# A change to a kernel

A Trainium2 kernel in Tile. Each change is traced through the code before it is run; then its result is given, and at the end why.

## The inputs

From the reference program:

~~~python
D_MODEL = 1024
BATCH = 1
SEQ = 256
DEPTH = 2
DEC_BATCH = 1
DEC_SEQ = 1024
PAST_LEN = 512
GRID_W = 64
D_MIX = 2 * D_MODEL
A_INNER = D_MIX // 2
A_HEAD_DIM = 64
A_HEADS = A_INNER // A_HEAD_DIM
A_GROUPS = 4
A_HPG = A_HEADS // A_GROUPS
A_D_STATE = 128
A_GN = A_GROUPS * A_D_STATE
A_CONV = 4
A_CONV_CH = A_INNER + 2 * A_GN
A_CHUNK = 128
A_IN = A_INNER + A_CONV_CH + 2 * A_HEADS
B_CH = D_MIX // 2
B_CONV = 31
B_IN = 3 * B_CH
L0_IN = A_IN + B_IN
L0_OUT = A_INNER + B_CH
C_WIDTH = D_MIX
C_GROUPS = 16
C_GROUP_DIM = C_WIDTH // C_GROUPS
C_CHUNK = 128
L1_IN = 3 * C_WIDTH
ALPHA = (2 * DEPTH) ** 0.25
BETA = (8 * DEPTH) ** -0.25
LN_EPS = 1e-5
RMS_EPS = 1e-5
POS_BASE = 10000.0
kernel_name = "hybrid_ssd_conformer_gmlp_diffusion_step"
_first_inputs = setup_inputs
_narrow_inputs = setup_inputs
~~~

The reference program's inputs, by name, type and shape:

~~~text
x_prompt: float32 [1, 256, 1024]
x_sample: float32 [1, 1024, 1024]
state_ssd_fwd_l0: float32 [1, 16, 64, 128]
state_ssd_bwd_l0: float32 [1, 16, 64, 128]
c: float32 [1, 1024]
c_ctx: float32 [1024]
ada_w_l0: float32 [1024, 3072]
ada_b_l0: float32 [3072]
w_in_l0: float32 [1024, 6176]
a_conv_w_l0: float32 [4, 2048]
a_conv_b_l0: float32 [2048]
a_dt_bias_f_l0: float32 [16]
a_dt_bias_b_l0: float32 [16]
a_log_f_l0: float32 [16]
a_log_b_l0: float32 [16]
a_d_l0: float32 [16]
a_norm_w_l0: float32 [1024]
b_conv_w_l0: float32 [31, 1024]
b_conv_b_l0: float32 [1024]
b_ln_g_l0: float32 [1024]
b_ln_b_l0: float32 [1024]
w_out_l0: float32 [2048, 1024]
ln_g_l0: float32 [1024]
ln_b_l0: float32 [1024]
ada_w_l1: float32 [1024, 3072]
ada_b_l1: float32 [3072]
w_in_l1: float32 [1024, 6144]
c_ln_g_l1: float32 [2048]
c_ln_b_l1: float32 [2048]
c_ws_l1: float32 [16, 128, 128]
c_bs_l1: float32 [16, 128]
w_out_l1: float32 [2048, 1024]
ln_g_l1: float32 [1024]
ln_b_l1: float32 [1024]
~~~

## The kernel

This version passes the check below. Parts that the changes do not touch are left out, as marked.

~~~python
from contextlib import ExitStack
import concourse.bass as bass
import concourse.tile as tile
from concourse import mybir
F32 = mybir.dt.float32
F32R = mybir.dt.float32r
AF = mybir.ActivationFunctionType
ALU = mybir.AluOpType
MULT, ADD, SUB, MAX, MIN, POW = ALU.mult, ALU.add, ALU.subtract, ALU.max, ALU.min, ALU.pow
# ... lines 10 to 19 stand in the diff
    _o += _w
NCOLS = _o
NROWS = 80
class Steps:
# ... lines 24 to 40 left out
    def flush(self):
        while self.q:
            self.q.pop()[1]()
def build(tc, I, O):
    nc = tc.nc
    V, S, G, PE, SP = nc.vector, nc.scalar, nc.gpsimd, nc.tensor, nc.sync
    with ExitStack() as ctx:
        sb = ctx.enter_context(tc.tile_pool(name="sb", bufs=1))
        pp = ctx.enter_context(tc.tile_pool(name="pp", bufs=1, space=bass.MemoryType.PSUM))
        dr = ctx.enter_context(tc.tile_pool(name="dr", bufs=1, space=bass.MemoryType.DRAM))
        Rh = sb.tile([128, NT, 8, 128], F32R, name="Rh")
# ... lines 52 to 58 stand in the diff
        def dram(name, shape):
            return O[name] if name in O else dr.tile(shape, F32, name=name)
        zD = dram("zD", [NT, 128, 1024])
# ... lines 62 to 68 left out
        grD = dram("grD", [2, 2, 1024])
# ... lines 70 to 72 left out
        fo = [0]
        def falloc(n, at=None):
            if at is not None:
                return F[:, at:at + n]
            a = F[:, fo[0]:fo[0] + n]
            fo[0] += n
            assert fo[0] <= NF, fo[0]
            return a
        cols = falloc(NCOLS)
        def col(name, a=0, b=None):
            o, w = COLS[name]
            return cols[:, o + a:o + (a + 1 if b is None else b)]
        ident = col("ident", 0, 128)
        trif = col("trif", 0, 128)
        trib = col("trib", 0, 128)
        ones = col("ones", 0, 128)
        rows = falloc(NROWS)
        sc = falloc(16)
        mod0 = falloc(48)
        mod1 = falloc(48)
# ... lines 93 to 107 stand in the diff
        def tch(ap):
            return ap.rearrange("p (t c) -> p t c", c=128)
        def bc(ap, n):
            return ap.rearrange("p (a o) -> p a o", o=1).to_broadcast([ap.shape[0], ap.shape[1], n])
        def bcm(ap, n):
            return ap.rearrange("p (o a) -> p o a", o=1).to_broadcast([ap.shape[0], n, ap.shape[1]])
        def mm(out, a, b, st, sp):
            PE.matmul(out=out, lhsT=a, rhs=b, start=st, stop=sp)
# ... lines 116 to 126 left out
        pieces = []
        def ring3(i):
            return Wr[:, i % 3, :], Wr[:, 3 + i % 3, :]
        class WStream:
# ... lines 131 to 134 left out
            def load(self):
# ... lines 136 to 138 left out
                src, n, _ = pieces[i]
                SP.dma_start(out=raw[i % 2][:, 0:n], in_=src)
                self.loaded += 1
            def need(self, i):
                while self.split_n <= i and self.split_n < len(pieces):
                    j = self.split_n
                    while self.loaded <= j:
                        self.load()
                    src, n, slot = pieces[j]
                    h, l = slot()
                    r = raw[j % 2][:, 0:n]
                    S.activation(out=h[:, 0:n], in_=r, func=AF.Copy)
                    e = V if self.eng == "v" else G
                    e.tensor_tensor(out=l[:, 0:n], in0=r, in1=h[:, 0:n].bitcast(F32), op=SUB)
                    pieces[j] = (src, n, (h, l))
                    self.split_n += 1
                    while self.loaded < self.split_n + 2 and self.loaded < len(pieces):
                        self.load()
            def get(self, i):
                self.need(i)
                return pieces[i][2]
        W = WStream()
        def add_piece(src, n, slot):
            pieces.append((src, n, slot))
            return len(pieces) - 1
        SUBS = [(0, 2), (2, 4), (6, 4)]
        def cm_sub(bank, wp, s):
# ... lines 166 to 168 left out
            for k in range(8):
# ... lines 170 to 172 left out
                mm(out, a, rl, False, False)
                mm(out, b, rh, False, k == 7)
        def tm_tile(out, wps, t, w):
            for k in range(8):
                h, l = wps[k // 4]
                q = k % 4
                a, b = h[:, q * w:(q + 1) * w], l[:, q * w:(q + 1) * w]
                rh, rl = Rh[:, t, k, :], Rl[:, t, k, :]
                mm(out, rh, a, k == 0, False)
# ... lines 182 to 191 stand in the diff
                cm_sub(b, wp, s)
                evac(s, b)
                sd.tick(T256 if s == 0 else T512)
        def split_r(t, src, eng):
            rh = Rh[:, t].rearrange("p k c -> p (k c)")
            rl = Rl[:, t].rearrange("p k c -> p (k c)")
            S.activation(out=rh, in_=src, func=AF.Copy)
            eng.tensor_tensor(out=rl, in0=src, in1=rh.bitcast(F32), op=SUB)
        def transposes(dst, srcs):
            for i, s in enumerate(srcs):
                PE.transpose(dst[:, i * 128:(i + 1) * 128], s, ident)
        with tc.manual_schedule():
            X0 = sb.tile([128, XW], F32, tag="X", name="X0")
            def xa(o, n):
                return X0[:, o:o + n]
            SP.dma_start(out=cols, in_=I["cols"])
# ... lines 208 to 284 stand in the diff
            u2 = xa(0, 1326)
            us = [cin[0], cin[1], u2]
# ... lines 287 to 293 stand in the diff
                G.memset(u[:, 0:15], 0.0)
                G.memset(u[:, 271:286], 0.0)
                G.memset(u[:, 1310:1325], 0.0)
            USEG = [(15, 256), (286, 512), (798, 512)]
            def conv31_steps(m):
                u, aD, aP = us[m % 3], accD[m % 2], accP[m % 2]
                wc = lambda k: col("cw31", m * 31 + k)
                n = 1295
                nd = 31 - POOL_TAPS
                st = []
# ... lines 304 to 312 left out
                def fin():
                    V.tensor_tensor(out=aD[:, 0:n], in0=aD[:, 0:n], in1=aP[:, 0:n], op=ADD)
                    SP.dma_start(out=cD[m, :, 0:256], in_=aD[:, 0:256])
                    SP.dma_start(out=cD[m, :, 256:1280], in_=aD[:, 271:1295])
                pi = 0
                for k in range(nd):
                    st.append((1.0, d0 if k == 0 else (lambda k=k: dk(k))))
                    while pi < POOL_TAPS and (pi + 1) * nd <= (k + 1) * POOL_TAPS:
                        st.append((0.0, (lambda k=nd + pi, f=(pi == 0): pk(k, f))))
# ... lines 322 to 365 stand in the diff
                ta, tb = sum(w for w, _ in a) or 1, sum(w for w, _ in b) or 1
                out, ia, ib, ca, cb = [], 0, 0, 0.0, 0.0
                while ia < len(a) or ib < len(b):
                    if ib >= len(b) or (ia < len(a) and ca / ta <= cb / tb):
                        out.append(a[ia]); ca += a[ia][0]; ia += 1
# ... lines 371 to 383 stand in the diff
                    n = SUBS[s][1] * 128
                    S.activation(out=sig[s], in_=b[:, 0:n], func=AF.Sigmoid)
                def e_val(s, b):
                    o, n = USEG[s]
                    V.tensor_tensor(out=u[:, o:o + n], in0=b[:, 0:n], in1=sig[s], op=MULT)
                def e_gate(s, b):
                    n = SUBS[s][1] * 128
                    t = sgt[(m * 3 + s) % 3]
                    S.activation(out=t[:, 0:n], in_=b[:, 0:n], func=AF.Silu)
# ... lines 393 to 398 stand in the diff
            lxn = [xa(4096 + i * 1024, 1024) for i in range(2)]
            lmb = [xa(6144 + i * 1024, 1024) for i in range(2)]
            def ln_stats(banks):
# ... lines 402 to 411 left out
            def lnb_steps():
                st = []
                tmp = {}
                def ld(t):
                    SP.dma_start(out=lct[t % 2].rearrange("p (m c) -> p m c", c=128),
                                 in_=cD[:, :, t * 128:(t + 1) * 128].rearrange("m p c -> p m c"))
                    SP.dma_start(out=lsg[t % 2].rearrange("p (m c) -> p m c", c=128),
                                 in_=sgD[:, :, t * 128:(t + 1) * 128].rearrange("m p c -> p m c"))
                def a(t):
# ... lines 421 to 424 left out
                    bk = [sd_bank(), sd_bank()]
# ... lines 426 to 430 left out
                def b(t):
                    x = lxn[t % 2]
                    bk = [sd_bank(), sd_bank()]
# ... lines 434 to 436 left out
                    for m in range(8):
                        S.activation(out=o[:, m * 128:(m + 1) * 128], in_=bk[m // 4][:, (m % 4) * 128:(m % 4 + 1) * 128],
                                     func=AF.Silu, scale=col("blng", m), bias=col("blnb", m))
                    G.tensor_tensor(out=o, in0=o, in1=lsg[t % 2], op=MULT)
                    SP.dma_start(out=mBD[t], in_=o)
                    if t + 2 < NT:
                        ld(t + 2)
                for t in range(NT + 1):
                    if t < NT:
                        st.append((1.0, (lambda t=t: a(t))))
                    if t >= 1:
# ... lines 448 to 454 stand in the diff
            yt = [falloc(256) for _ in range(2)]
            dtr = falloc(80)
            dtw = [zsil[1][:, 0:80], zsil[1][:, 80:160]]
            assert fo[0] <= NF
# ... lines 459 to 469 stand in the diff
                dt, Ac, eA, wd, dec = dts[g % 2]
                x = dtr
                n, r = dtw
                V.tensor_scalar(out=n, in0=x, scalar1=-1.0, scalar2=None, op0=MULT)
                V.tensor_tensor(out=n, in0=n, in1=x, op=MIN)
                S.activation(out=n, in_=n, func=AF.Exp)
# ... lines 476 to 487 left out
                for d in range(2):
                    V.tensor_tensor(out=dA[:, d * 40:(d + 1) * 40].rearrange("p (c h) -> p c h", h=4),
                                    in0=dt[:, d * 40:(d + 1) * 40].rearrange("p (c h) -> p c h", h=4),
                                    in1=bcm(arow[:, d * 16 + 4 * g:d * 16 + 4 * g + 4], NT), op=MULT)
            def dt_chain2(g):
                dt, Ac, eA, wd, dec = dts[g % 2]
                dA = dtw[0]
                bk = sd_bank()
                mm(bk[:, 0:40], trif, dA[:, 0:40], True, True)
                mm(bk[:, 40:80], trib, dA[:, 40:80], True, True)
                mm(bk[:, 80:160], ones, dA, True, True)
# ... lines 499 to 515 stand in the diff
                    return slice(d * 40 + c * 4, d * 40 + c * 4 + 4)
                def h4(ap):
                    return ap.rearrange("p (h d) -> p h d", d=64)
                def tk(c):
                    return tok[:, c * 512:(c + 1) * 512]
                def prep(c):
                    o = coff(c)
                    bk = sd_bank()
                    transposes(bk, [x0[:, o:o + 128], x1[:, o:o + 128], Bm[:, o:o + 128]])
# ... lines 525 to 553 stand in the diff
                        SP.dma_start(out=a[:, d * 512:(d + 1) * 512],
# ... lines 555 to 622 stand in the diff
                        ab_load(c + 2)
                def scc(c):
                    y = yt[c % 2]
                    bk = sd_bank()
                    transposes(bk, [y[:, 0:128], y[:, 128:256]])
# ... lines 628 to 646 stand in the diff
                zp, b4 = wG[g]
                sd.begin(pend, 78.0 if g else 26.0)
                pend = []
                W.eng = "v"
                W.need(zp[1])
                W.need(zp[1] + 1)
                wps = [W.get(zp[0]), W.get(zp[1])]
                for t in range(NT):
# ... lines 655 to 662 stand in the diff
                    sd.tick(T256)
                dt_chain(g)
# ... lines 665 to 667 left out
                for j in range(4):
# ... lines 669 to 677 left out
                    def e_c(s, b, ib=ib):
                        o, n = [(2, 256), (260, 512), (772, 512)][s]
                        S.activation(out=ib[:, o:o + n], in_=b[:, 0:n], func=AF.Copy)
                    cm_block(b4[j], e_c)
                    w4 = lambda k: col("cw4", ch * 4 + k)
                    V.tensor_scalar(out=ob, in0=ib[:, 0:1282], scalar1=w4(0), scalar2=None, op0=MULT)
                    for k in (1, 2, 3):
                        V.scalar_tensor_tensor(out=ob, in0=ib[:, k:k + 1282], scalar=w4(k), in1=ob, op0=MULT, op1=ADD)
# ... lines 686 to 691 stand in the diff
                def ld(t):
                    SP.dma_start(out=rawt[t % 2], in_=mix[t])
                ld(0)
                ld(1)
                done = [0]
                def sp(t):
                    while done[0] <= t and done[0] < NT:
# ... lines 699 to 746 left out
            def out_second(mix, wl, ysrc, pre, fin, rawt, yrt, eng):
                sd.begin([], 1.0)
                def ld(t):
                    SP.dma_start(out=rawt[t % 2], in_=mix[t])
# ... lines 751 to 766 left out
                for t in range(NT):
                    sp(t + 1)
                    bk = [mm_bank(), mm_bank()]
# ... lines 770 to 799 left out
            def fin0(t, bk, y):
# ... lines 801 to 810 left out
                def late():
                    b2 = [sd_bank(), sd_bank()]
                    for h in range(2):
                        transposes(b2[h], [o[:, (4 * h + i) * 128:(4 * h + i + 1) * 128] for i in range(4)])
                    for k in range(8):
                        src = b2[k // 4][:, (k % 4) * 128:(k % 4 + 1) * 128]
                        dst = y[:, k * 128:(k + 1) * 128]
                        if k % 2:
                            S.activation(out=dst, in_=src, func=AF.Identity, scale=A1[:, 2 * k + r:2 * k + r + 1],
                                         bias=B1[:, 2 * k + r:2 * k + r + 1])
# ... lines 821 to 884 left out
            def mixg(g, s):
                t0, nt = SUBS[s]
                bk = sd_bank()
# ... lines 888 to 892 left out
            def norm_steps(g):
                st = []
# ... lines 895 to 903 left out
            for g in range(16):
                if 1 <= g < 15:
                    vload(g + 1)
                st = []
                if g < 15:
                    st = norm_steps(g + 1) + [(4.0, (lambda s=s: mixg(g + 1, s))) for s in range(3)]
                sd.begin(st, 26.0)
                s_ = st_[g % 2]
                def e_u(s, b):
# ... lines 913 to 920 left out
                    sl_ = s_[:, t0 * 128:(t0 + nt) * 128]
# ... lines 922 to 977 left out
def _layout(inp):
    import numpy as np
    f = lambda n: np.asarray(inp[n])
    A = {}
# ... lines 982 to 987 left out
    def cmb(w, s):
        return w[:, s:s + 128].reshape(8, 128, 128).transpose(1, 0, 2).reshape(128, 1024)
    def tmp2(w, idx):
        b = w[:, idx].reshape(2, 4, 128, len(idx)).transpose(0, 2, 1, 3)
        return b.reshape(2, 128, 4 * len(idx))
    w = f("w_in_l0")
    A["wB"] = np.stack([np.stack([cmb(w, o + 128 * m) for o in (4128, 3104, 5152)]) for m in range(8)])
    A["wA"] = np.stack([np.stack([cmb(w, 1024 + 256 * g), cmb(w, 1152 + 256 * g), cmb(w, 2048 + 128 * g), cmb(w, 2560 + 128 * g)])
                        for g in range(4)])
    A["wz"] = np.stack([tmp2(w, np.concatenate([np.arange(256 * g, 256 * g + 256), 3072 + 4 * g + np.arange(4),
# ... lines 998 to 1004 stand in the diff
    w1 = f("w_in_l1")
    A["wv"] = np.stack([tmp2(w1, 2048 + np.arange(256 * nb, 256 * nb + 256)) for nb in range(8)])
    A["wug"] = np.stack([np.stack([cmb(w1, 128 * g), cmb(w1, 4096 + 128 * g)]) for g in range(16)])
    A["cws"] = f("c_ws_l1").transpose(0, 2, 1)
    A["cbs"] = f("c_bs_l1").reshape(-1)
    A["clng"] = f("c_ln_g_l1")
    A["clnb"] = f("c_ln_b_l1")
    for n, k in (("lng0r", "ln_g_l0"), ("lnb0r", "ln_b_l0"), ("lng1r", "ln_g_l1"), ("lnb1r", "ln_b_l1")):
        A[n] = f(k)
    A["stf"] = f("state_ssd_fwd_l0")[0].reshape(1024, 128).T
    A["stb"] = f("state_ssd_bwd_l0")[0].reshape(1024, 128).T
    cond = np.stack([f("c_ctx"), f("c")[0]], 0)
    i = np.arange(128)
    parts = {
        "ident": np.eye(128, dtype=np.float32),
# ... lines 1020 to 1025 stand in the diff
        "cb4": pcol(f("a_conv_b_l0")), "normw": pcol(f("a_norm_w_l0")),
        "cw31": f("b_conv_w_l0").T.reshape(8, 128, 31).transpose(1, 0, 2).reshape(128, 248),
        "cb31": pcol(f("b_conv_b_l0")), "blng": pcol(f("b_ln_g_l0")), "blnb": pcol(f("b_ln_b_l0")),
        "lng0": pcol(f("ln_g_l0")), "lnb0": pcol(f("ln_b_l0")),
# ... lines 1030 to 1036 stand in the diff
    c = np.arange(64, dtype=np.float32)[:, None] * fr
    er = np.concatenate([np.sin(r), np.cos(r)], -1)
    ec = np.concatenate([np.sin(c), np.cos(c)], -1)
    A["posr_t"], A["posc_t"] = er, ec
    A["posr_c"] = er.T.reshape(4, 128, 16).transpose(1, 0, 2).reshape(128, 64)
    A["posc_c"] = ec.T.reshape(4, 128, 64).transpose(1, 0, 2).reshape(128, 256)
    return {k: np.ascontiguousarray(v) for k, v in A.items()}
_OUTS = {"yp": (256, 1024), "ys": (1024, 1024), "hf": (128, 1024), "hb": (128, 1024)}
def kernel(**inputs):
# ... lines 1046 to 1048 left out
    A = _layout(inputs)
    nc = bacc.Bacc("TRN2", target_bir_lowering=False, num_devices=1)
    I = {k: nc.dram_tensor("in_" + k, v.shape, mybir.dt.from_np(v.dtype), kind="ExternalInput").ap() for k, v in A.items()}
    O = {k: nc.dram_tensor("out_" + k, s, F32, kind="ExternalOutput").ap() for k, s in _OUTS.items()}
# ... lines 1053 to 1060 left out
~~~

## The check

Each version is built for the chip and then run in the instruction-level simulator with its race detector on. The run must end, and the outputs must be finite and agree with the reference within bounds. A version can fail by a data race, a semaphore race, a deadlock, NaN or inf, wrong values, a read of memory that it has not written, or a refusal by the build. The simulator fills memory that was never written with NaN and refuses most reads of bytes that still belong to an earlier tile. Tile gives a tile its slot at its first write; tiles of one tag take their slots in the order in which the code first writes them, while other ready work may be reordered; a deadlock over slots is found when the kernel is built.

## Change 1, to the kernel above

~~~diff
--- before.py
+++ after.py
@@ -10,10 +10,10 @@
 ALPHA = 4.0 ** 0.25
 EPS = 1e-5
 NT = 10
-POOL_TAPS = 8
+POOL_TAPS = 7
 COLS = {}
 _o = 0
-for _n, _w in [("ident", 128), ("trif", 128), ("trib", 128), ("ones", 128), ("cond", 16),
+for _n, _w in [("ident", 128), ("trif", 128), ("trib", 128), ("ones", 128), ("cond", 16), ("sel", 2),
                ("adab0", 24), ("adab1", 24), ("cw4", 64), ("cb4", 16), ("normw", 8),
                ("cw31", 248), ("cb31", 8), ("blng", 8), ("blnb", 8), ("lng0", 8), ("lnb0", 8)]:
     COLS[_n] = (_o, _w)
@@ -52,7 +52,8 @@
         Rl = sb.tile([128, NT, 8, 128], F32R, name="Rl")
         WS = 1056
         Wr = sb.tile([128, 6, WS], F32R, name="Wr")
-        NF = 16128
+        C4 = sb.tile([128, 8, 4], F32R, name="C4")
+        NF = 16096
         F = sb.tile([128, NF], F32, name="F")
         XW = 10240
         PS = [pp.tile([128, 512], F32, name=f"ps{i}") for i in range(8)]
@@ -93,15 +94,17 @@
         A1 = falloc(16)
         B1 = falloc(16)
         arow = falloc(32)
+        normh = falloc(8)
         mhalf = falloc(16)
         dts = [[falloc(80) for _ in range(5)] for _ in range(2)]
         raw = [falloc(WS) for _ in range(2)]
         FB = fo[0]
         mmi = [0]
+        nmm = [3]
         sdi = [0]
         def mm_bank():
             mmi[0] += 1
-            return PS[(mmi[0] - 1) % 4]
+            return PS[(mmi[0] - 1) % nmm[0]]
         def sd_bank():
             sdi[0] += 1
             return PS[4 + (sdi[0] - 1) % 4]
@@ -182,10 +185,10 @@
                 mm(out, rh, b, False, False)
                 mm(out, rl, a, False, k == 7)
         sd = Steps()
+        ada_at = {}
         T256, T512 = 2.6, 5.2
         def cm_block(pi, evac):
-            W.get(pi)
-            W.need(pi + 1)
+            W.need(pi + (2 if pi in ada_at else 1))
             wp = W.get(pi)
             for s in range(3):
                 b = mm_bank()
@@ -208,77 +211,109 @@
             S.dma_start(out=rows, in_=I["rows"].partition_broadcast(128))
             posr = falloc(64)
             posc = falloc(256)
+            V.memset(mhalf, -0.5)
+            V.tensor_scalar(out=normh, in0=col("normw", 0, 8), scalar1=0.5, scalar2=None, op0=MULT)
+            S.activation(out=arow, in_=rows[:, 32:64], func=AF.Exp)
+            V.tensor_scalar(out=arow, in0=arow, scalar1=-1.0, scalar2=None, op0=MULT)
+            S.activation(out=sc, in_=col("cond", 0, 16), func=AF.Silu)
+            sc2 = sc.rearrange("p (k r) -> p k r", r=2)
+            S.activation(out=C4[:, :, 0:2], in_=sc2, func=AF.Copy)
+            V.tensor_tensor(out=C4[:, :, 2:4], in0=sc2, in1=C4[:, :, 0:2].bitcast(F32), op=SUB)
             S.dma_start(out=posr, in_=I["posr_c"])
             S.dma_start(out=posc, in_=I["posc_c"])
-            gb = falloc(1024)
-            S.dma_start(out=gb[0:2], in_=I["adab_g"][0].partition_broadcast(2))
-            V.memset(mhalf, -0.5)
-            S.activation(out=sc, in_=col("cond", 0, 16), func=AF.Silu)
-            S.activation(out=arow, in_=rows[:, 32:64], func=AF.Exp)
-            V.tensor_scalar(out=arow, in0=arow, scalar1=-1.0, scalar2=None, op0=MULT)
-            gates = falloc(1024)
-            def ada_cols(layer, ct, rawt, bank):
-                for k in range(8):
-                    mm(bank[:, 2 * ct:2 * ct + 2], rawt[:, k * 128:(k + 1) * 128], sc[:, 2 * k:2 * k + 2], k == 0, k == 7)
-            def ada_gate(layer, ct, rawt, bank):
-                for k in range(8):
-                    mm(bank[0:2, (ct % 4) * 128:(ct % 4) * 128 + 128], sc[:, 2 * k:2 * k + 2], rawt[:, k * 128:(k + 1) * 128], k == 0, k == 7)
-            adaraw = [xa(i * 1024, 1024) for i in range(10)]
-            order = []
+            def ada_piece(pi, q, bank):
+                h, l = W.get(pi)
+                for kk in range(2):
+                    k = 2 * q + kk
+                    mm(bank[0:4, :], C4[:, k, :], h[:, kk * 512:(kk + 1) * 512], k == 0, False)
+                    mm(bank[0:4, :], C4[:, k, :], l[:, kk * 512:(kk + 1) * 512], False, k == 7)
+            def ada_rows(rowt, bank, layer, j):
+                SP.dma_start(out=rowt[4:5, :], in_=I["adab"][layer:layer + 1, j * 512:(j + 1) * 512])
+                V.tensor_copy(rowt[0:4, :], bank[0:4, :])
+            def ada_cols(rowt, bank, mod, j):
+                for c in range(4):
+                    mm(bank[:, 2 * c:2 * c + 2], rowt[0:5, c * 128:(c + 1) * 128], col("sel", 0, 2)[0:5], True, True)
+                V.tensor_copy(mod[:, 8 * j:8 * j + 8], bank[:, 0:8])
+            def ada_gate(rowt, bank, layer, j):
+                mm(bank[0:2, :], col("sel", 0, 2)[0:5], rowt[0:5, :], True, True)
+                V.tensor_copy(rowt[0:2, :], bank[0:2, :])
+                SP.dma_start(out=grD[layer, :, (j - 4) * 512:(j - 3) * 512], in_=rowt[0:2, :])
+            aord = (0, 2, 1, 3)
+            wa0 = {j: [add_piece(I["ada0"][j, q], 1024, (lambda i=len(pieces): ring3(i))) for q in range(4)] for j in aord}
+            W.need(0)
+            xb = [falloc(1280) for _ in range(4)] + [xa(i * 1280, 1280) for i in range(4)]
+            tf = [falloc(1280) for _ in range(2)]
+            ar = [xa(5120 + i * 512, 512) for i in range(2)]
             for k in range(8):
-                order += [k, 8 + k]
-            order += list(range(16, 24))
-            xb = [falloc(1280) for _ in range(4)]
-            tf = [falloc(1280) for _ in range(2)]
-            li = [0]
-            def ada_load0(n):
-                while li[0] < min(n, 24):
-                    i = li[0]
-                    SP.dma_start(out=adaraw[i % 10], in_=I["ada0"][order[i]])
-                    li[0] += 1
-            for k in range(4):
                 S.dma_start(out=xb[k], in_=I["xT"][k])
-            ada_load0(10)
-            abank = PS[0]
-            mod0v = mod0.rearrange("p (c r) -> p c r", r=2)
-            for k in range(8):
-                for ct in (k, 8 + k):
-                    i = order.index(ct)
-                    ada_cols(0, ct, adaraw[i % 10], PS[k % 4])
-                    ada_load0(i + 11)
-                    V.tensor_tensor(out=mod0v[:, ct, :], in0=PS[k % 4][:, 2 * ct:2 * ct + 2],
-                                    in1=col("adab0", ct).to_broadcast([128, 2]), op=ADD)
-                V.tensor_scalar(out=mod0v[:, 8 + k, :], in0=mod0v[:, 8 + k, :], scalar1=1.0, scalar2=None, op0=ADD)
-                x = xb[k % 4]
-                xl = x[:, 256:1280].rearrange("p (r c) -> p r c", c=64)
+                xl = xb[k][:, 256:1280].rearrange("p (r c) -> p r c", c=64)
                 if k < 4:
                     pe_ = bc(posr[:, k * 16:(k + 1) * 16], 64)
                 else:
                     pe_ = bcm(posc[:, (k - 4) * 64:(k - 3) * 64], 16)
                 G.tensor_tensor(out=xl, in0=xl, in1=pe_, op=ADD)
-                t = tf[k % 2]
-                for r, (a, b) in enumerate(((0, 256), (256, 1280))):
-                    V.tensor_scalar(out=t[:, a:b], in0=x[:, a:b], scalar1=mod0v[:, 8 + k, r:r + 1],
-                                    scalar2=mod0v[:, k, r:r + 1], op0=MULT, op1=ADD)
-                if k + 4 < 8:
-                    S.dma_start(out=xb[k % 4], in_=I["xT"][k + 4])
-                S.activation(out=Rh[:, :, k, :], in_=tch(t), func=AF.Copy)
-                V.tensor_tensor(out=Rl[:, :, k, :], in0=tch(t), in1=Rh[:, :, k, :].bitcast(F32), op=SUB)
-            for ct in range(16, 24):
-                i = order.index(ct)
-                ada_gate(0, ct - 16, adaraw[i % 10], PS[4 + (ct - 16) // 4])
-            for h in range(2):
-                V.tensor_tensor(out=gates[0:2, h * 512:(h + 1) * 512], in0=PS[4 + h][0:2, :],
-                                in1=gb[0:2, h * 512:(h + 1) * 512], op=ADD)
-            S.dma_start(out=grD[0], in_=gates[0:2])
+            for n, j in enumerate(aord):
+                bank = PS[n % 2]
+                for q in range(4):
+                    W.need(wa0[j][q] + 1)
+                    ada_piece(wa0[j][q], q, bank)
+                ada_rows(ar[n % 2], bank, 0, j)
+                ada_cols(ar[n % 2], PS[2], mod0, j)
+                if j < 2:
+                    continue
+                sl_ = mod0[:, 8 * j:8 * j + 8]
+                V.tensor_scalar(out=sl_, in0=sl_, scalar1=1.0, scalar2=None, op0=ADD)
+                for k in range((j - 2) * 4, (j - 2) * 4 + 4):
+                    x, t = xb[k], tf[k % 2]
+                    for r, (a, b) in enumerate(((0, 256), (256, 1280))):
+                        V.tensor_scalar(out=t[:, a:b], in0=x[:, a:b], scalar1=mod0[:, 16 + 2 * k + r:17 + 2 * k + r],
+                                        scalar2=mod0[:, 2 * k + r:2 * k + r + 1], op0=MULT, op1=ADD)
+                    S.activation(out=Rh[:, :, k, :], in_=tch(t), func=AF.Copy)
+                    V.tensor_tensor(out=Rl[:, :, k, :], in0=tch(t), in1=Rh[:, :, k, :].bitcast(F32), op=SUB)
             fo[0] = FB
-            wB = [[add_piece(I["wB"][m, j], 1024, (lambda i=len(pieces): ring3(i))) for j in range(3)] for m in range(8)]
+            def add3(src, n=1024):
+                i = len(pieces)
+                return add_piece(src, n, lambda: ring3(i))
+            adaq = [(0, j, q) for j in (4, 5) for q in range(4)] + [(1, j, q) for j in range(6) for q in range(4)]
+            adaq.reverse()
+            def add_cm(src, with_ada):
+                i = add3(src)
+                if with_ada and adaq:
+                    l, j, q = adaq.pop()
+                    ada_at[i] = (l, j, q)
+                    add3(I[f"ada{l}"][j, q])
+                return i
+            wB = [[add_cm(I["wB"][m, j], 3 * m + j >= 8) for j in range(3)] for m in range(8)]
             wG = []
             for g in range(4):
-                z = [add_piece(I["wz"][g, q], 1056, (lambda i=len(pieces): ring3(i))) for q in range(2)]
-                b4 = [add_piece(I["wA"][g, j], 1024, (lambda i=len(pieces): ring3(i))) for j in range(4)]
+                z = [add3(I["wz"][g, q], 1056) for q in range(2)]
+                b4 = [add_cm(I["wA"][g, j], True) for j in range(4)]
                 wG.append((z, b4))
-            wOB = [[add_piece(I["wout0"][1, nb, q], 1024, (lambda i=len(pieces): ring3(i))) for q in range(2)] for nb in range(4)]
+            wOB = [[add3(I["wout0"][1, nb, q]) for q in range(2)] for nb in range(4)]
+            assert not adaq
+            zsil = [falloc(256) for _ in range(2)]
+            rowt = F[:, fo[0] - 512:fo[0]]
+            def ada_next(i):
+                if i not in ada_at:
+                    return
+                l, j, q = ada_at[i]
+                bank = PS[3]
+                ada_piece(i + 1, q, bank)
+                if q < 3:
+                    return
+                ada_rows(rowt, bank, l, j)
+                if j >= 4:
+                    ada_gate(rowt, bank, l, j)
+                    return
+                ada_cols(rowt, bank, mod1, j)
+                if j == 3:
+                    m1 = mod1.rearrange("p (c r) -> p c r", r=2)
+                    a1 = A1.rearrange("p (c r) -> p c r", r=2)
+                    b1 = B1.rearrange("p (c r) -> p c r", r=2)
+                    V.tensor_scalar(out=a1, in0=m1[:, 8:16, :], scalar1=1.0, scalar2=None, op0=ADD)
+                    V.tensor_tensor(out=b1, in0=a1, in1=bc(col("lnb0", 0, 8), 2), op=MULT)
+                    V.tensor_tensor(out=b1, in0=b1, in1=m1[:, 0:8, :], op=ADD)
+                    V.tensor_tensor(out=a1, in0=a1, in1=bc(col("lng0", 0, 8), 2), op=MULT)
             cin = [falloc(1326) for _ in range(2)]
             cm = [falloc(1282) for _ in range(4)]
             cmflat = F[:, fo[0] - 4 * 1282:fo[0]]
@@ -287,7 +322,6 @@
             accD = [xa(1326, 1296), xa(2622, 1296)]
             accP = [xa(3918, 1296), xa(5214, 1296)]
             tmpP = xa(6510, 1296)
-            ada1raw = [xa(7806 + i * 1024, 1024) for i in range(2)]
             sig = [cmflat[:, 0:256], cmflat[:, 256:768], cmflat[:, 768:1280]]
             sgt = [cmflat[:, 1280 + i * 512:1280 + (i + 1) * 512] for i in range(3)]
             for u in us:
@@ -322,44 +356,6 @@
                         pi += 1
                 st.append((1.0, fin))
                 return st
-            def ada1_steps():
-                st = []
-                def ld(i):
-                    SP.dma_start(out=ada1raw[i % 2], in_=I["ada1"][i])
-                def cs(ct):
-                    b = PS[4]
-                    ada_cols(1, ct, ada1raw[ct % 2], b)
-                    if ct + 2 < 24:
-                        ld(ct + 2)
-                def gt(ct):
-                    ada_gate(1, ct - 16, ada1raw[ct % 2], PS[5 + (ct - 16) // 4])
-                    if ct + 2 < 24:
-                        ld(ct + 2)
-                def first():
-                    ld(0)
-                    ld(1)
-                def fin():
-                    m1 = mod1.rearrange("p (c r) -> p c r", r=2)
-                    V.tensor_tensor(out=m1[:, 0:16, :], in0=PS[4][:, 0:32].rearrange("p (c r) -> p c r", r=2),
-                                    in1=bc(col("adab1", 0, 16), 2), op=ADD)
-                    a1 = A1.rearrange("p (c r) -> p c r", r=2)
-                    b1 = B1.rearrange("p (c r) -> p c r", r=2)
-                    V.tensor_scalar(out=a1, in0=m1[:, 8:16, :], scalar1=1.0, scalar2=None, op0=ADD)
-                    V.tensor_tensor(out=b1, in0=a1, in1=bc(col("lnb0", 0, 8), 2), op=MULT)
-                    V.tensor_tensor(out=b1, in0=b1, in1=m1[:, 0:8, :], op=ADD)
-                    V.tensor_tensor(out=a1, in0=a1, in1=bc(col("lng0", 0, 8), 2), op=MULT)
-                    gs = cmflat[:, 2816:3840]
-                    gbt = cmflat[:, 3840:4864]
-                    SP.dma_start(out=gbt[0:2], in_=I["adab_g"][1].partition_broadcast(2))
-                    for h in range(2):
-                        V.tensor_tensor(out=gs[0:2, h * 512:(h + 1) * 512], in0=PS[5 + h][0:2, :],
-                                        in1=gbt[0:2, h * 512:(h + 1) * 512], op=ADD)
-                    SP.dma_start(out=grD[1], in_=gs[0:2])
-                st.append((1.0, first))
-                for ct in range(24):
-                    st.append((1.0, (lambda ct=ct: (cs if ct < 16 else gt)(ct))))
-                st.append((1.0, fin))
-                return st
             def merge(a, b):
                 if not b:
                     return a
@@ -371,13 +367,9 @@
                     else:
                         out.append(b[ib]); cb += b[ib][0]; ib += 1
                 return out
-            ada1 = ada1_steps()
+            W.eng = "g"
             for m in range(8):
                 st = conv31_steps(m - 1) if m else []
-                if 1 <= m <= 6:
-                    k = (len(ada1) + 6 - m) // (7 - m)
-                    st = merge(st, ada1[:k])
-                    ada1 = ada1[k:]
                 sd.begin(st, 39.0)
                 u = us[m % 3]
                 def e_glu(s, b):
@@ -393,6 +385,7 @@
                     S.dma_start(out=sgD[m, :, SUBS[s][0] * 128:SUBS[s][0] * 128 + n], in_=t[:, 0:n])
                 for j, e in enumerate((e_glu, e_val, e_gate)):
                     cm_block(wB[m][j], e)
+                    ada_next(wB[m][j])
             pend = conv31_steps(7)
             lct = [xa(i * 1024, 1024) for i in range(2)]
             lsg = [xa(2048 + i * 1024, 1024) for i in range(2)]
@@ -448,7 +441,6 @@
                         st.append((1.0, (lambda t=t - 1: b(t))))
                 return st
             lnb = lnb_steps()
-            zsil = [falloc(256) for _ in range(2)]
             zst = [falloc(256) for _ in range(2)]
             mst = [falloc(256)]
             AB = [falloc(1024) for _ in range(2)]
@@ -459,11 +451,9 @@
             tok = xa(0, 5120)
             Hb = xa(5120, 2560)
             Hf = [xa(7680 + i * 256, 256) for i in range(2)]
-            Mt = xa(8192, 256)
-            cbfb = xa(8448, 256)
-            X2 = [xa(8704 + i * 256, 256) for i in range(2)]
-            tt = xa(9216, 512)
-            hm = [xa(9728 + i * 256, 256) for i in range(2)]
+            cbd = xa(8192, 512)
+            cbfb = xa(8704, 256)
+            X2 = [xa(8960 + i * 256, 256) for i in range(3)]
             def coff(c):
                 return c * 128 if c < 2 else 258 + (c - 2) * 128
             def dt_chain(g):
@@ -499,17 +489,17 @@
                 b2 = sd_bank()
                 mm(b2[0:40, 0:128], dA[:, 0:40], trif, True, True)
                 mm(b2[0:40, 128:256], dA[:, 40:80], trib, True, True)
-                V.tensor_copy(Ac, bk[:, 0:80])
+                V.tensor_scalar(out=Ac, in0=bk[:, 0:80], scalar1=-1.0, scalar2=None, op0=MULT)
                 ro = zsil[0]
                 V.tensor_copy(ro[0:40, :], b2[0:40, 0:256])
                 SP.dma_start(out=abD[g].rearrange("d p i -> p d i"), in_=ro[0:40, :].rearrange("p (d i) -> p d i", i=128))
                 S.activation(out=eA, in_=bk[:, 0:80], func=AF.Exp)
                 S.activation(out=dec, in_=bk[:, 80:160], func=AF.Exp)
-                V.tensor_tensor(out=wd, in0=bk[:, 80:160], in1=Ac, op=SUB)
+                V.tensor_tensor(out=wd, in0=bk[:, 80:160], in1=Ac, op=ADD)
                 S.activation(out=wd, in_=wd, func=AF.Exp)
                 V.tensor_tensor(out=wd, in0=wd, in1=dt, op=MULT)
             def ssd_steps(g, cms):
-                dt, Ac, eA, wd, dec = dts[g % 2]
+                dt, nA, eA, wd, dec = dts[g % 2]
                 x0, x1, Bm, Cm = cms
                 st = []
                 def sl(d, c):
@@ -525,29 +515,32 @@
                     mm(bk[:, 384:512], Bm[:, o:o + 128], Cm[:, o:o + 128], True, True)
                     S.activation(out=tk(c), in_=bk[:, :], func=AF.Copy)
                 def xw(c, d):
-                    G.tensor_tensor(out=h4(X2[c % 2]), in0=h4(tk(c)[:, 0:256]), in1=bc(wd[:, sl(d, c)], 64), op=MULT)
+                    G.tensor_tensor(out=h4(X2[c % 3]), in0=h4(tk(c)[:, 0:256]), in1=bc(wd[:, sl(d, c)], 64), op=MULT)
                 def hbv(c):
                     return Hb[:, c * 256:(c + 1) * 256]
-                def p1(c):
-                    if c == 9:
+                def upd(out, h, c, d, s_):
+                    for i in range(4):
+                        q = slice(i * 64, (i + 1) * 64)
+                        V.scalar_tensor_tensor(out=out[:, q], in0=h[:, q], scalar=dec[:, sl(d, c)][:, i:i + 1], in1=s_[:, q],
+                                               op0=MULT, op1=ADD)
+                border = [9, 8, 7, 6, 5, 4, 3, 1, 0]
+                def p1(n):
+                    c = border[n]
+                    if n == 0:
                         SP.dma_start(out=hbv(9), in_=I["stb"][:, g * 256:(g + 1) * 256])
-                        xw(9, 1)
-                    if c == 2:
-                        xw(1, 1)
-                        return
+                        SP.dma_start(out=Hf[0], in_=I["stf"][:, g * 256:(g + 1) * 256])
+                        xw(border[0], 1)
+                        xw(border[1], 1)
                     bk = sd_bank()
-                    mm(bk[:, 0:256], tk(c)[:, 256:384], X2[c % 2], True, True)
-                    nxt = {3: None, 1: 0, 0: None}.get(c, c - 1)
-                    if nxt is not None:
-                        xw(nxt, 1)
+                    mm(bk[:, 0:256], tk(c)[:, 256:384], X2[c % 3], True, True)
+                    if n + 2 < 9:
+                        xw(border[n + 2], 1)
                     if c == 1:
                         V.tensor_copy(hbv(0), bk[:, 0:256])
                         return
-                    o = hm[0] if c == 0 else hbv(c - 1)
-                    G.tensor_tensor(out=h4(hm[c % 2]), in0=h4(hbv(c)), in1=bc(dec[:, sl(1, c)], 64), op=MULT)
-                    V.tensor_tensor(out=o, in0=hm[c % 2], in1=bk[:, 0:256], op=ADD)
+                    upd(hbv(1) if c == 0 else hbv(c - 1), hbv(c), c, 1, bk[:, 0:256])
                     if c == 0:
-                        SP.dma_start(out=O["hb"][:, g * 256:(g + 1) * 256], in_=hm[0])
+                        SP.dma_start(out=O["hb"][:, g * 256:(g + 1) * 256], in_=hbv(1))
                 def ab_load(c):
                     a = AB[c % 2]
                     for d in range(2):
@@ -555,68 +548,63 @@
                                      in_=abD[g, d, c * 4:c * 4 + 4, :].rearrange("h i -> (h i)").partition_broadcast(128))
                     SP.dma_start(out=zst[c % 2], in_=zD[c, :, g * 256:(g + 1) * 256])
                 def sa(c):
-                    if c == 0:
-                        ab_load(0)
-                        ab_load(1)
                     a = AB[c % 2]
-                    for d in range(2):
-                        for h in range(4):
-                            o = d * 512 + h * 128
-                            G.tensor_scalar(out=a[:, o:o + 128], in0=a[:, o:o + 128], scalar1=Ac[:, sl(d, c)][:, h:h + 1],
-                                            scalar2=0.0, op0=SUB, op1=MIN)
-                    G.tensor_tensor(out=a[:, 0:512], in0=a[:, 0:512], in1=a[:, 512:1024], op=ADD)
+                    cbt = tk(c)[:, 384:512]
+                    G.tensor_tensor(out=cbfb[:, 0:128], in0=cbt, in1=trif, op=MULT)
+                    G.tensor_tensor(out=cbfb[:, 128:256], in0=cbt, in1=trib, op=MULT)
+                    for h in range(4):
+                        q, q2 = slice(h * 128, (h + 1) * 128), slice(512 + h * 128, 640 + h * 128)
+                        G.tensor_scalar(out=a[:, q2], in0=a[:, q2], scalar1=nA[:, sl(1, c)][:, h:h + 1], scalar2=None, op0=ADD)
+                        V.scalar_tensor_tensor(out=a[:, q], in0=a[:, q], scalar=nA[:, sl(0, c)][:, h:h + 1], in1=a[:, q2],
+                                               op0=ADD, op1=MIN)
                     S.activation(out=a[:, 512:1024], in_=a[:, 0:512], func=AF.Exp)
-                    cbt = tk(c)[:, 384:512]
-                    V.tensor_tensor(out=cbfb[:, 0:128], in0=cbt, in1=trif, op=MULT)
-                    V.tensor_tensor(out=cbfb[:, 128:256], in0=cbt, in1=trib, op=MULT)
                     for h in range(4):
-                        m_ = a[:, h * 128:(h + 1) * 128]
-                        V.tensor_scalar(out=m_, in0=cbfb[:, 0:128], scalar1=dt[:, sl(0, c)][:, h:h + 1], scalar2=None, op0=MULT)
-                        V.scalar_tensor_tensor(out=m_, in0=cbfb[:, 128:256], scalar=dt[:, sl(1, c)][:, h:h + 1], in1=m_, op0=MULT, op1=ADD)
-                    V.tensor_tensor(out=a[:, 0:512], in0=a[:, 0:512], in1=a[:, 512:1024], op=MULT)
+                        q = slice(h * 128, (h + 1) * 128)
+                        G.tensor_scalar(out=cbd[:, q], in0=cbfb[:, 0:128], scalar1=dt[:, sl(0, c)][:, h:h + 1], scalar2=None, op0=MULT)
+                        V.scalar_tensor_tensor(out=cbd[:, q], in0=cbfb[:, 128:256], scalar=dt[:, sl(1, c)][:, h:h + 1],
+                                               in1=cbd[:, q], op0=MULT, op1=ADD)
                     if c != 9:
                         xw(c, 0)
+                    V.tensor_tensor(out=a[:, 0:512], in0=a[:, 512:1024], in1=cbd, op=MULT)
                 def sb_(c):
                     a = AB[c % 2]
                     o = coff(c)
                     b1, b2 = sd_bank(), sd_bank()
                     hf = Hf[c % 2]
-                    if c == 2:
-                        SP.dma_start(out=hf, in_=I["stf"][:, g * 256:(g + 1) * 256])
                     hasf, hasb = c != 0, c != 1
                     if hasb:
                         mm(b2[:, 256:512], Cm[:, o:o + 128], hbv(c), True, True)
                     if c != 9:
-                        mm(b1[:, 256:512], tk(c)[:, 256:384], X2[c % 2], True, True)
+                        mm(b1[:, 256:512], tk(c)[:, 256:384], X2[c % 3], True, True)
                     if hasf:
                         mm(b2[:, 0:256], Cm[:, o:o + 128], hf, True, True)
                     for h in range(4):
                         mm(b1[:, h * 64:(h + 1) * 64], a[:, h * 128:(h + 1) * 128], tk(c)[:, h * 64:(h + 1) * 64], True, True)
                     if c == 0:
                         V.tensor_copy(Hf[1], b1[:, 256:512])
+                    elif c == 1:
+                        upd(hbv(0), hf, c, 0, b1[:, 256:512])
+                        SP.dma_start(out=O["hf"][:, g * 256:(g + 1) * 256], in_=hbv(0))
                     elif c != 9:
-                        q = Hf[(c + 1) % 2]
-                        G.tensor_tensor(out=h4(hm[0]), in0=h4(hf), in1=bc(dec[:, sl(0, c)], 64), op=MULT)
-                        if c == 1:
-                            V.tensor_tensor(out=hm[1], in0=hm[0], in1=b1[:, 256:512], op=ADD)
-                            SP.dma_start(out=O["hf"][:, g * 256:(g + 1) * 256], in_=hm[1])
-                        else:
-                            V.tensor_tensor(out=q, in0=hm[0], in1=b1[:, 256:512], op=ADD)
+                        upd(Hf[(c + 1) % 2], hf, c, 0, b1[:, 256:512])
                     y = yt[c % 2]
-                    xd = Mt
-                    G.tensor_tensor(out=h4(xd), in0=h4(tk(c)[:, 0:256]), in1=bc(rows[:, 64 + 4 * g:68 + 4 * g], 64), op=MULT)
-                    V.tensor_tensor(out=y, in0=xd, in1=b1[:, 0:256], op=ADD)
+                    for h in range(4):
+                        q = slice(h * 64, (h + 1) * 64)
+                        V.scalar_tensor_tensor(out=y[:, q], in0=tk(c)[:, q], scalar=rows[:, 64 + 4 * g + h:65 + 4 * g + h], in1=b1[:, q],
+                                               op0=MULT, op1=ADD)
                     for d, has in ((0, hasf), (1, hasb)):
                         if has:
-                            q = tt[:, d * 256:(d + 1) * 256]
-                            V.tensor_tensor(out=h4(q), in0=h4(b2[:, d * 256:(d + 1) * 256]), in1=bc(eA[:, sl(d, c)], 64), op=MULT)
-                            G.tensor_tensor(out=y, in0=y, in1=q, op=ADD)
-                    G.tensor_tensor(out=y, in0=y, in1=zst[c % 2], op=MULT)
+                            for h in range(4):
+                                q = slice(h * 64, (h + 1) * 64)
+                                V.scalar_tensor_tensor(out=y[:, q], in0=b2[:, d * 256 + h * 64:d * 256 + (h + 1) * 64],
+                                                       scalar=eA[:, sl(d, c)][:, h:h + 1], in1=y[:, q], op0=MULT, op1=ADD)
+                    z = zst[c % 2]
+                    G.tensor_tensor(out=y, in0=y, in1=z, op=MULT)
                     ss = small(1)
-                    S.activation(out=Mt, in_=y, func=AF.Square, accum_out=ss)
+                    S.activation(out=z, in_=y, func=AF.Square, accum_out=ss)
                     t1 = small(1)
                     rs = small(1)
-                    G.tensor_scalar(out=t1, in0=ss, scalar1=1.0 / 256, scalar2=EPS, op0=MULT, op1=ADD)
+                    G.tensor_scalar(out=t1, in0=ss, scalar1=1.0 / 1024, scalar2=EPS, op0=MULT, op1=ADD)
                     G.tensor_tensor(out=rs, in0=t1, in1=mhalf[:, 0:1], op=POW)
                     S.activation(out=y, in_=y, func=AF.Identity, scale=rs)
                     if c + 2 < NT:
@@ -628,19 +616,25 @@
                     m_ = mst[0]
                     for i in range(2):
                         S.activation(out=m_[:, i * 128:(i + 1) * 128], in_=bk[:, i * 128:(i + 1) * 128], func=AF.Identity,
-                                     scale=col("normw", 2 * g + i))
+                                     scale=normh[:, 2 * g + i:2 * g + i + 1])
                     S.dma_start(out=mAD[c, :, 2 * g * 128:(2 * g + 2) * 128], in_=m_)
+                def ab01():
+                    ab_load(0)
+                    ab_load(1)
                 for c in range(NT):
                     st.append((0.7, (lambda c=c: prep(c))))
-                for c in range(9, -1, -1):
-                    st.append((1.0, (lambda c=c: p1(c))))
-                for c in range(NT + 2):
+                for n in range(9):
+                    st.append((0.7, (lambda n=n: p1(n))))
+                    if n == 4:
+                        st.append((0.0, ab01))
+                st.append((1.0, lambda: sa(0)))
+                for c in range(NT + 1):
                     if c < NT:
-                        st.append((2.0, (lambda c=c: sa(c))))
-                    if 1 <= c <= NT:
-                        st.append((3.0, (lambda c=c - 1: sb_(c))))
-                    if c >= 2:
-                        st.append((0.5, (lambda c=c - 2: scc(c))))
+                        st.append((1.5, (lambda c=c: sb_(c))))
+                    if c >= 1:
+                        st.append((0.5, (lambda c=c - 1: scc(c))))
+                    if c + 1 < NT:
+                        st.append((1.5, (lambda c=c + 1: sa(c))))
                 return st
             ci = [0]
             for g in range(4):
@@ -655,8 +649,9 @@
                     b = mm_bank()
                     tm_tile(b[:, 0:264], wps, t, 264)
                     zt = zsil[t % 2]
-                    S.activation(out=zt, in_=b[:, 0:256], func=AF.Silu)
-                    S.dma_start(out=zD[t, :, g * 256:(g + 1) * 256], in_=zt)
+                    S.activation(out=zt, in_=b[:, 0:256], func=AF.Tanh, scale=0.5)
+                    V.scalar_tensor_tensor(out=zt, in0=zt, scalar=1.0, in1=b[:, 0:256], op0=ADD, op1=MULT)
+                    SP.dma_start(out=zD[t, :, g * 256:(g + 1) * 256], in_=zt)
                     V.tensor_tensor(out=dtr.rearrange("p (d c h) -> p d c h", d=2, h=4)[:, :, t, :],
                                     in0=b[:, 256:264].rearrange("p (d h) -> p d h", h=4),
                                     in1=rows[:, 0:32].rearrange("p (d h) -> p d h", h=16)[:, :, 4 * g:4 * g + 4], op=ADD)
@@ -686,6 +681,7 @@
                     S.activation(out=ob, in_=ob, func=AF.Silu, bias=col("cb4", ch))
                     if j == 0:
                         dt_chain2(g)
+                    ada_next(b4[j])
                 pend = pend + ssd_steps(g, cms)
             def out_first(mix, wl, ydst, rawt, yst, eng, tmain=104.0, steps=()):
                 sd.begin(list(steps), tmain)
@@ -998,7 +994,7 @@
                                                 3088 + 4 * g + np.arange(4)])) for g in range(4)])
     for l in (0, 1):
         a = f(f"ada_w_l{l}")
-        A[f"ada{l}"] = np.stack([cmb(a, 128 * i) for i in range(24)])
+        A[f"ada{l}"] = a.reshape(4, 2, 128, 6, 512).transpose(3, 0, 2, 1, 4).reshape(6, 4, 128, 1024)
         wo = f(f"w_out_l{l}")
         A[f"wout{l}"] = np.stack([np.stack([tmp2(wo[h * 1024:(h + 1) * 1024], np.arange(256 * nb, 256 * nb + 256))
                                             for nb in range(4)]) for h in range(2)])
@@ -1020,6 +1016,7 @@
         "trif": (i[:, None] <= i[None, :]).astype(np.float32),
         "trib": (i[:, None] >= i[None, :]).astype(np.float32),
         "ones": np.ones((128, 128), np.float32),
+        "sel": np.array([[1, 0], [0, 1], [1, 0], [0, 1], [1, 1]] + [[0, 0]] * 123, np.float32),
         "cond": cond.reshape(2, 8, 128).transpose(2, 1, 0).reshape(128, 16),
         "adab0": pcol(f("ada_b_l0")), "adab1": pcol(f("ada_b_l1")),
         "cw4": f("a_conv_w_l0").T.reshape(16, 128, 4).transpose(1, 0, 2).reshape(128, 64),
@@ -1030,7 +1027,7 @@
     }
     A["cols"] = np.concatenate([parts[n] for n in COLS], 1)
     A["rows"] = np.concatenate([f("a_dt_bias_f_l0"), f("a_dt_bias_b_l0"), f("a_log_f_l0"), f("a_log_b_l0"), f("a_d_l0")])
-    A["adab_g"] = np.stack([f("ada_b_l0")[2048:], f("ada_b_l1")[2048:]])
+    A["adab"] = np.stack([f("ada_b_l0"), f("ada_b_l1")])
     q = np.arange(256, dtype=np.float32) / np.float32(256)
     fr = (np.float32(1.0) / (np.float32(10000.0) ** q)).astype(np.float32)
     r = np.arange(16, dtype=np.float32)[:, None] * fr
~~~

### Trace

1. Inventory, in diff order.
 - Constants: `POOL_TAPS` 8 to 7; `sel` (2 columns) added to `COLS`.
 - Tiles: `C4` [128,8,4] F32R added; `NF` 16128 to 16096; `normh` added.
 - Banks: `mm_bank` rotates over PS[0..2].
 - `cm_block` looks two pieces ahead when an ada piece follows.
 - Startup: ada weights become row-form matmuls through `Wr`, turned with `sel`; eight `xb` buffers; `ar` rows in X.
 - Pieces: 32 ada pieces interleaved in wB/wG, accumulating in PS[3]; `rowt` aliases `zsil`; ada1 steps removed.
 - SSD: negated `Ac`, three `X2` slots, `cbd`; `Mt`, `tt`, `hm` removed; new step order.
 - z gate: Tanh form, norm constants changed, zD store on SP.
 - Host: ada layout, `sel`, `adab`.

2. Space. In bytes per partition, Rh and Rl take 40960 each, Wr 6·1056·4 = 25344, X 40960. F was 64512 and is now 64384; C4 adds 8·4·4 = 128. The sum was 212736 and stays 212736, against about 212992. Any unseen small tile keeps its room.

3. F offsets. `NCOLS` is 954. Then rows 1034, sc 1050, mod0/mod1 1146, A1/B1 1178, arow 1210, normh 1218, mhalf 1234, dts 2034, raw 4146 = FB. Startup adds 320 + 5120 + 2560, ending at 12146. The later phase: zsil 4658, cin 7310, cm 12438, zst 12950, mst 13206, AB 15254, yt 15766, dtr 15846. The limit is 16096, so `assert fo[0] <= NF` holds. Where `small` lives is left out.

4. Does the new ada product have the right operands? Host `reshape(4,2,128,6,512).transpose(3,0,2,1,4)` gives [j,q,p,kk,n], so `k = 2 * q + kk` matches. `C4[:, k, :]` is [128,4], high pair then low pair; out is `bank[0:4, :]`, 512 fp32, one bank. The first matmul has start at k == 0 and the following ones have none. Rows 0,2 and 1,3 hold the two halves of each condition. `ada_rows` puts the bias in row 4. `sel` rows [1,0],[0,1],[1,0],[0,1],[1,1] sum them. K=5 on both operands, both F32, all five rows written. For column form, `2*c` in block j lands at 8j+2c = 2·ct, the old layout.

5. Startup order. `aord` is 0,2,1,3. At n=1 (j=2) k=0..3 use mod0[0:8] and mod0[16:24], written by j=0 and j=2. At n=3 (j=3) k=4..7 use [8:16] and [24:32]. Only j≥2 gets +1. X holds xb at 0..5120 and ar at 5120..6144, disjoint. All eight x are loaded before use.

6. Ring of three. Startup pieces are 0..15; `W.need(16)` at the end stops on `self.split_n < len(pieces)`. wB starts at 16. At a block pi with an ada partner, `need(pi+2)` fills slot (pi+2)%3, which is that of pi-1. Was pi-1 read already? It was either a cm piece or an ada piece, and `ada_next(wB[m][j])` runs right after its block, so yes. At z, zp[0], zp[1] and zp[1]+1 occupy three different slots; the ada piece before zp[0] is already consumed. Then b4[0]+1 and +2 replace the z weights after all ten tiles.

7. Ada count. wB indices 8..23 give 16, wG gives 16; the queue holds 8 + 24 = 32. `assert not adaq` passes. q=3 falls at wB indices 11, 15, 19, 23 and then at b4[3] of every g.

8. Can `rowt` destroy live `zsil` data? `dtw` lies in zsil[1] and is live from `dt_chain(g)` until `dt_chain2(g)`. The latter runs at j == 0. `rowt` is written only at q == 3, which is b4[3]. `ro` also leaves earlier, its DMA ordered by Tile's overlap tracking on F. The next z loop writes zsil afterwards. No conflict, but one block's shift would have caused one.

9. PS[3] stays open over four blocks. `mm_bank` yields (n-1)%3 and `sd_bank` yields 4..7, so neither clears its bits. After q=3 the V copy to rowt precedes the sel matmul back into the bank, whose copy precedes the next start. With three banks, out_second's pairs become (0,1),(2,0); a read deferred past the next pair would break, and those reading lines are left out. The split-off `late()` takes fresh `sd_bank()`s rather than `bk`.

10. Are A1/B1 ready? j=3 of layer 1 completes at g=1; m1[:, 0:8] and [8:16] come from j=0..3. grD[0] is done in wB, grD[1] at g=2 and g=3, before the output projection.

11. z gate: (tanh(z/2)+1)·z = 2·silu(z). Then y doubles, squares grow fourfold, and `1.0 / 1024` gives the old mean, so rs is unchanged. `normh` restores the half. Only one PSUM input in that stt.

12. Decay matrix. With nA = -A, wd = total + nA agrees. For i>j the forward difference is ≤0 and the backward one ≥0; for i<j reversed; on the diagonal both are about 0. The minimum therefore equals the old sum of clamped terms. GpSimd touches `a`, `cbfb`, `cbd`, `tk`, all SBUF.

13. X layout: Hf 7680..8192, cbd 8192..8704, cbfb to 8960, X2 to 9728; in bounds. p1 by hand: n=0 writes slots 0 (c=9) and 2 (c=8), reads 0, writes 1 (c=7). n=4: reads c=5 slot 2, writes c=3 slot 0, last read by c=6. n=6: reads c=3 slot 0, then writes c=0 slot 0. n=8 reads it. Each overwrite follows its reader.

14. States. c=3 writes hbv(2); c=1 copies into hbv(0); c=0 writes hbv(1), which no chunk reads because `hasb` is false at c=1. sb_(0) reads hbv(0) before sb_(1) overwrites it for `hf`. Hf[0] holds stf from p1(0): c=0 writes Hf[1], c=1 writes hbv(0), so c=2 finds stf.

15. Step order: sa(0), sb_(0), sa(1), sb_(1), scc(0), sa(2). AB, zst and yt alternate; ab_load(c+2) follows the last reads of AB and zst in sb_(c). ab01 precedes sa(0), and abD[g] was stored in dt_chain2. Weights sum to about 48; the ten preps finish early in the 78 ticks, before x0's buffer is rewritten, and Cm's reads end at the last tick of block j=3. The tick body is left out.

16. Conv: nd = 24; at k=23, 7·24 ≤ 24·7, so all seven Pool taps are emitted. Removed names `hm`, `tt`, `Mt`, `gates` have no printed reader left.

17. Forecast: no fault follows from the printed lines. The riskiest access is `rowt` over `zsil` with PS[3] open, closed by q == 3 landing on b4[3] after `dt_chain2(g)` and by `PS[(mmi[0] - 1) % nmm[0]]`. What remains is unseen readers of three-bank pairs. A pass is expected.

Verdict before the run: it passes the check (chance of passing: 80 in 100).

### Result

The version passed the check.

## Why change 1 passed

A near version produced NaN or inf:

~~~text
NonfiniteError: dt.float32@F_67_set+13526:[[16096, 128], [1, 128]]_acted has 520 nonfinite elements, 3.173828125%
~~~

From that version to this one:

~~~diff
--- before.py
+++ after.py
@@ -452,7 +452,7 @@
             Hb = xa(5120, 2560)
             Hf = [xa(7680 + i * 256, 256) for i in range(2)]
-            cbd = xa(8192, 1024)
-            cbfb = xa(9216, 256)
-            X2 = [xa(9472 + i * 256, 256) for i in range(3)]
+            cbd = xa(8192, 512)
+            cbfb = xa(8704, 256)
+            X2 = [xa(8960 + i * 256, 256) for i in range(3)]
             def coff(c):
                 return c * 128 if c < 2 else 258 + (c - 2) * 128
@@ -553,16 +553,18 @@
                     G.tensor_tensor(out=cbfb[:, 0:128], in0=cbt, in1=trif, op=MULT)
                     G.tensor_tensor(out=cbfb[:, 128:256], in0=cbt, in1=trib, op=MULT)
-                    for d in range(2):
-                        for h in range(4):
-                            o = d * 512 + h * 128
-                            S.activation(out=a[:, o:o + 128], in_=a[:, o:o + 128], func=AF.Exp, bias=nA[:, sl(d, c)][:, h:h + 1])
-                            G.tensor_scalar(out=cbd[:, o:o + 128], in0=cbfb[:, d * 128:(d + 1) * 128],
-                                            scalar1=dt[:, sl(d, c)][:, h:h + 1], scalar2=None, op0=MULT)
+                    for h in range(4):
+                        q, q2 = slice(h * 128, (h + 1) * 128), slice(512 + h * 128, 640 + h * 128)
+                        G.tensor_scalar(out=a[:, q2], in0=a[:, q2], scalar1=nA[:, sl(1, c)][:, h:h + 1], scalar2=None, op0=ADD)
+                        V.scalar_tensor_tensor(out=a[:, q], in0=a[:, q], scalar=nA[:, sl(0, c)][:, h:h + 1], in1=a[:, q2],
+                                               op0=ADD, op1=MIN)
+                    S.activation(out=a[:, 512:1024], in_=a[:, 0:512], func=AF.Exp)
+                    for h in range(4):
+                        q = slice(h * 128, (h + 1) * 128)
+                        G.tensor_scalar(out=cbd[:, q], in0=cbfb[:, 0:128], scalar1=dt[:, sl(0, c)][:, h:h + 1], scalar2=None, op0=MULT)
+                        V.scalar_tensor_tensor(out=cbd[:, q], in0=cbfb[:, 128:256], scalar=dt[:, sl(1, c)][:, h:h + 1],
+                                               in1=cbd[:, q], op0=MULT, op1=ADD)
                     if c != 9:
                         xw(c, 0)
-                    for d in range(2):
-                        o = slice(d * 512, (d + 1) * 512)
-                        V.scalar_tensor_tensor(out=a[:, o], in0=a[:, o], scalar=1.0, in1=cbd[:, o], op0=MIN, op1=MULT)
-                    V.tensor_tensor(out=a[:, 0:512], in0=a[:, 0:512], in1=a[:, 512:1024], op=ADD)
+                    V.tensor_tensor(out=a[:, 0:512], in0=a[:, 512:1024], in1=cbd, op=MULT)
                 def sb_(c):
                     a = AB[c % 2]
~~~

The easiest place to break was the decay matrix in `sa(c)`. For each pair of positions one direction's difference is at most 0 and the other's at least 0, and the non-negative one can be large.

The passing version adds `nA[:, sl(1, c)]` to the second half of `a`. It then forms `op0=ADD, op1=MIN` against the forward sum, and only afterwards runs `S.activation(out=a[:, 512:1024], in_=a[:, 0:512], func=AF.Exp)`. Exp therefore sees the non-positive member, and its result is at most about 1.

The near version ran Exp with `bias=nA[...]` on each direction unclamped. Its `scalar=1.0 ... op0=MIN` came only after Exp had written. The message says `_acted`, an activation's output, of pattern [1, 128] over 128 partitions: 520 of 16384 elements, 3.17 percent. That is one head block of that loop, with positive exponents overflowing fp32.

The printed allocations put `AB[0]` at 13206 to 14230, and 13526 lies inside. It is 320 past the start, not a multiple of 128, so some allocation is likely unprinted, and the head and direction stay unnamed.

The deciding rule, that exp of a large positive number overflows, is arithmetic; the refusal at the write comes from the message. No chip run is shown.

The trace in hindsight. The forecast was right. Step 12 decided it: "The minimum therefore equals the old sum of clamped terms" is true. It did not say that taking the minimum before Exp is what keeps Exp finite, so the numeric risk was closed only implicitly, and step 17 ranked `rowt` over `zsil` as riskiest instead. One clause is false. Step 8 ends with "one block's shift would have caused one", but `ada_next(b4[j])` stands after `dt_chain2(g)` even at j == 0, so a q == 3 on any of the four b4 blocks would still find the `dtw` data dead. Step 17 repeats the point by making the landing on b4[3] the safeguard; the order of those two calls is what closes it. Step 6 also says pi-1 was "either a cm piece or an ada piece", while for b4[0] it is zp[1], a case that its last sentence covers. Step 3's offsets rest on the printed allocations; the message's 13526 suggests they miss some, and the passing build settles that `NF` suffices. Steps 9 and 15 rested on left-out readers and on the left-out tick body; the pass settles both for this simulator. Step 9 named a doubt, not a fault.

To carry over. When a change reorders clamp and Exp in a masked decay product, check the sign of the exponent on the masked side: where it can be large and positive, a MIN or another clamp or mask must stand before Exp, since a clamp or mask after it comes too late for the finiteness check.
